# A change to a kernel

A Trainium2 kernel in raw Bass. Each change is traced through the code before it is run; then its result is given, and at the end why.

## The inputs

From the reference program:

~~~python
D_MODEL = 1024
BATCH = 1
SEQ = 1024
DEPTH = 1
D_MIX = D_MODEL
RET_HEADS = 4
RET_QK_DIM = 64
RET_V_DIM = 128
RET_QK = RET_HEADS * RET_QK_DIM
RET_WIDTH = RET_HEADS * RET_V_DIM
GDN_HEADS = 4
GDN_HEAD_DIM = 128
GDN_WIDTH = GDN_HEADS * GDN_HEAD_DIM
CONV_K = 4
CONV_CH = 3 * GDN_WIDTH
CHUNK = 128
ROPE_BASE = 10000.0
NORM_EPS = 1e-6
PEER_HEADS = 8
PEER_KEYS = 128
PEER_EXPERTS = PEER_KEYS * PEER_KEYS
PEER_QDIM = 256
PEER_HALF = PEER_QDIM // 2
PEER_TOPK = 16
PEER_BLOCK = 128
SPLITS = (RET_QK, RET_QK, RET_WIDTH, RET_WIDTH, GDN_WIDTH, GDN_WIDTH, GDN_WIDTH, GDN_WIDTH, GDN_HEADS, GDN_HEADS)
IN_COLS = sum(SPLITS)
kernel_name = 'hybrid_retention_gdn_peer'
_drawn_inputs = setup_inputs
def setup_inputs(seed: int = 0) -> dict:
    key = jax.random.key(seed)
    ks = jax.random.split(key, 16)
    f32 = jnp.float32
    def nrm(k, shape, scale):
        return jax.random.normal(k, shape, f32) * scale
    x = nrm(ks[0], (BATCH, SEQ, D_MODEL), 1.0)
    ln1_w = 1.0 + nrm(ks[1], (DEPTH, D_MODEL), 0.02)
    w_in = nrm(ks[2], (DEPTH, D_MODEL, IN_COLS), D_MODEL ** -0.5)
    ret_norm_w = 1.0 + nrm(ks[3], (DEPTH, RET_WIDTH), 0.02)
    conv_w = nrm(ks[4], (DEPTH, CONV_K, CONV_CH), CONV_K ** -0.5)
    A_log = jnp.log(jax.random.uniform(ks[5], (DEPTH, GDN_HEADS), f32, 1.0, 16.0))
    dt = jnp.exp(jax.random.uniform(ks[6], (DEPTH, GDN_HEADS), f32, np.log(1e-3), np.log(1e-1)))
    dt_bias = dt + jnp.log(-jnp.expm1(-dt))
    gdn_norm_w = 1.0 + nrm(ks[7], (DEPTH, GDN_HEAD_DIM), 0.02)
    w_out = nrm(ks[8], (DEPTH, D_MIX, D_MODEL), D_MIX ** -0.5)
    ln2_w = 1.0 + nrm(ks[9], (DEPTH, D_MODEL), 0.02)
    peer_wq = nrm(ks[10], (DEPTH, D_MODEL, PEER_HEADS * PEER_QDIM), D_MODEL ** -0.5)
    peer_keys = nrm(ks[11], (DEPTH, PEER_HEADS, 2, PEER_KEYS, PEER_HALF), PEER_HALF ** -0.5)
    peer_u = nrm(ks[12], (DEPTH, PEER_EXPERTS, D_MODEL), D_MODEL ** -0.5)
    peer_v = nrm(ks[13], (DEPTH, PEER_EXPERTS, D_MODEL), PEER_HEADS ** -0.5)
    lnf_w = 1.0 + nrm(ks[14], (D_MODEL,), 0.02)
    return {'x': x, 'ln1_w': ln1_w, 'w_in': w_in, 'ret_norm_w': ret_norm_w, 'conv_w': conv_w,
            'A_log': A_log, 'dt_bias': dt_bias, 'gdn_norm_w': gdn_norm_w, 'w_out': w_out,
            'ln2_w': ln2_w, 'peer_wq': peer_wq, 'peer_keys': peer_keys, 'peer_u': peer_u,
            'peer_v': peer_v, 'lnf_w': lnf_w}
def setup_inputs(seed=0):
    import zlib
    import numpy as np
    out = dict(_drawn_inputs(seed))
    spreads = {}
    factors = {'ret_norm_w': 43.566, 'gdn_norm_w': 40.732, 'lnf_w': 23.71, 'ln2_w': 17.854}
    for name, (base, spread) in spreads.items():
        noise = np.random.default_rng([zlib.crc32(name.encode()), seed]).standard_normal(out[name].shape)
        drawn = base * np.exp(spread * noise) if base else spread * noise
        out[name] = __import__('jax').numpy.asarray(drawn.astype(out[name].dtype))
    for name, factor in factors.items():
        out[name] = (out[name] * factor).astype(out[name].dtype)
    return out
~~~

## The kernel

This version passes the check below. Parts that the changes do not touch are left out, as marked.

~~~python
from contextlib import ExitStack
import concourse.bass as bass
import numpy as np
from concourse import mybir
ALU = mybir.AluOpType
ACT = mybir.ActivationFunctionType
AX = mybir.AxisListType.X
F32 = mybir.dt.float32
U32 = mybir.dt.uint32
P = 128
D = 1024
KT = D // P
SEQ = 1024
NCH = SEQ // P
H = 4
DV = 128
EPS = 1e-6
WB = 256
IN_BLOCKS, OUT_BLOCKS, Q_BLOCKS = 14, 4, 8
BLOCKS = IN_BLOCKS + OUT_BLOCKS + Q_BLOCKS
PH, TOPK, KEYS = 8, 16, 128
SLOTS = PH * TOPK
PAIRS = SLOTS // 2
STEPS = NCH * PAIRS
LAG = 1
RING = 10
DIAGS = 6
DOTS = 16
LEVELS = 7
LOWEST = -3.0e38
CANDS = 4 * TOPK + (TOPK - 4) * 4
# ... lines 32 to 38 stand in the diff
IN_NAMES = ("gk", "gq", "gv", "rqk", "rv", "rg", "gz")
LATE_NAMES, LATE_EVENTS = IN_NAMES[3:], ("qk_in", "vr_in", "gR_in", "gG_in")
AHEAD = {"start": (0,), "alone": (0,), "first": (0, 1), "second": ()}
def uses_of(kind):
    def projection(name, event, m=1, i=0):
# ... lines 44 to 55 stand in the diff
    xT = projection("xT0", "hT", 2, both), projection("xT1", "hT", 2, 1)
    uses = [u for pair in zip(*xT) for u in pair]
    for i, name in ((1, "gk"), (0, "gq"), (2, "gv")):
        if i == (0 if kind == "start" else 1):
# ... lines 60 to 70 stand in the diff
    mixed = own(("wT", "wT", 1, 0), ("vnew", "vnew", 1, 0), ("gdn_out", "gdn_norm", 1, 0),
                ("gdn_kv", "gdn_state", 1, 0))
    mT0, mT1 = own(("mT0", "mT", 2, 0)), own(("mT1", "mT", 2, 1))
    outs, h2T = own(("out0", "x2", 2, 0), ("out1", "x2", 2, 1)), own(("h2T0", "h2T", 2, both), ("h2T1", "h2T", 2, 1))
    rep = own(*[(f"rep{i}", "rep", 4, i) for i in range(4)])
    if kind == "start":
        uses += mT0 + mixed[1:] + mT1 + h2T + own(("q0a", "first_q", 1, 0), ("s0a", "first_s", 1, 0),
                                              ("q0b", "qT", 4, 0), ("s0b", "scores", 4, 0)) + rep
        for i in range(1, 4):
            uses += own((f"q{i}", "qT", 4, i), (f"s{i}", "scores", 4, i))
        return uses
    uses += mixed + mT0 + mT1 + outs + h2T
    for g in range(2):
        uses += own(*[(f"q{i}", "qT", 4, i) for i in (2 * g, 2 * g + 1)])
        uses += own(*[(f"s{i}", "scores", 4, i) for i in (2 * g, 2 * g + 1)])
    return uses + rep
KINDS = ("start", "alone", "first", "second")
USES = {kind: uses_of(kind) for kind in KINDS}
NUSES = {kind: len(USES[kind]) for kind in KINDS}
def started(per, n):
    return sum(per[KIND[m]] for m in range(n))
ALL_USES = [(n, *u) for n in range(NCH) for u in USES[KIND[n]]]
PLACE = {(n, u[0]): started(NUSES, n) + i for n in range(NCH) for i, u in enumerate(USES[KIND[n]])}
def last_fills():
    places = []
    for n, kind in enumerate(KIND):
        if kind == "start":
            places += [None if name in LATE_NAMES else PLACE[n, name] for name in IN_NAMES] + [None, None]
# ... lines 99 to 108 stand in the diff
def loads_of(buffer, k):
# ... lines 110 to 115 stand in the diff
        self.n, self.kind, self.pair = n, KIND[n], KIND[0:n].count("first")
        self.rows_loads = n + 1 - KIND[0:n + 1].count("second")
        self.set = int(self.kind == "second")
        self.ahead = AHEAD[self.kind]
# ... lines 120 to 131 stand in the diff
    return window(n)[1] - window(n)[0]
class Stream:
    def __init__(self, peer_turn, parts=1, known=lambda step: True):
        self.peer_turn, self.parts, self.known, self.done = peer_turn, parts, known, 0
    def __call__(self, place):
        end = min(place - 1e-6, STEPS + LAG)
        while (self.done + 1) / self.parts - 1 < end:
            if not self.known(self.done // self.parts):
                assert self.done // self.parts >= end
                break
            self.peer_turn(*(divmod(self.done, self.parts) if self.parts > 1 else (self.done,)))
            self.done += 1
def chunks(upto, route, mix):
    for n in range(-1, NCH):
        first, last = window(n)
        route(n, lambda f: upto(first + f * (last - first)))
# ... lines 148 to 156 stand in the diff
def build(nc, x, w, w_ab, keysT, uv_tab, cols, rows, head_rows, tables, rope, qdec, small, out):
    with ExitStack() as ctx:
        def sb(name, shape, dt=F32):
            return ctx.enter_context(nc.sbuf_tensor(name, [P, *shape], dt))
        def sem(name):
            return ctx.enter_context(nc.semaphore(name))
        tab = sb("tab", [TAB, P])
        ident, causal, ones = (tab[:, i, :] for i in range(3))
        level_mask = [tab[:, 3 + i, :] for i in range(LEVELS)]
        ret_decay = tab[:, 3 + LEVELS:3 + LEVELS + H, :]
# ... lines 167 to 170 left out
        lnT = sb("lnT", [2, KT])
# ... lines 172 to 178 left out
        w_ab_sb = sb("w_ab_sb", [KT, 2 * H])
        keys_sb = sb("keys_sb", [16, P])
        wbuf = [sb(f"wbuf{i}", [KT, WB]) for i in range(2)]
        acc = [sb(f"acc{i}", [D]) for i in range(2)]
        rowbuf = sb("rowbuf", [D])
        actT = sb("actT", [KT, P])
        actT_ahead = sb("actT_ahead", [KT, P])
        x_ahead = actT_ahead[:, :, :].rearrange("p k t -> p (k t)")
        qk_r = [sb(f"qk_r{i}", [2 * H, 2, 32]) for i in range(2)]
        v_r = [sb(f"v_r{i}", [H, DV]) for i in range(2)]
        gate_r = [sb(f"gate_r{i}", [H, DV]) for i in range(2)]
        gate_g = [sb(f"gate_g{i}", [H, DV]) for i in range(2)]
# ... lines 191 to 211 left out
        NT, attnT, T, TT, Pm, kbe, vb, kbT = (half(i) for i in range(8))
# ... lines 213 to 219 left out
        of_q, of_k, root = slice(64, 68), slice(68, 72), slice(72, 80)
# ... lines 221 to 224 left out
        top_v, top_if, best = piece(0, 16), piece(1, 16), piece(2, PH)
# ... lines 226 to 238 left out
        y_ps = [ctx.enter_context(nc.psum_tensor(f"y_ps{i}", [P, 512], F32)) for i in range(2)]
        per_chunk = {
            "ss1": 1, "sqrt1": 1, "rstd1": 1, "x_norm": 1, "rot": 1, "ret_qd": 1, "ret_out_ready": 1, "sqrt_ret": 1,
            "ret_mixed": 1, "conv_done": 3, "silu_conv": 3, "sq": 1, "beta_k": 1, "sp_in": 1, "exp_ab": 1,
            "ln_ab": 1, "beta_g": 1, "diff": 1, "exp_diff": 1, "small_exp": 1, "kst_scale": 1, "qd": 1,
            "kbe": 1, "T_init": 1, "gdn_ss": 1, "sqrt_gdn": 1, "mixed": 1, "ss2": 1, "sqrt2": 1, "rstd2": 1,
            "gated": PAIRS, "gelu": PAIRS, "y_sum": 2, "yss": 1, "sqrt_y": 1, "y_out": 1,
# ... lines 246 to 252 stand in the diff
        ahead_loaded, x2_loaded = sem("ahead_loaded"), sem("x2_loaded")
        const_in, x_loaded, y_stored = sem("const_in"), sem("x_loaded"), sem("y_stored")
        start_up, other_half = sem("start_up"), sem("other_half")
        w_loaded = [sem(f"w_loaded{i}") for i in range(2)]
        w_free = sem("w_free")
        early_loaded = [sem(f"early_loaded{i}") for i in range(RING)]
        uv_loaded = [sem(f"uv_loaded{i}") for i in range(RING)]
        u_used, v_used, diag_made = sem("u_used"), sem("v_used"), sem("diag_made")
        mix_chain, peer_chain = sem("mix_chain"), sem("peer_chain")
        late_in, rope_loaded = sem("late_in"), sem("rope_loaded")
# ... lines 263 to 268 stand in the diff
        def filled(eng, name, c):
            eng.wait_ge(full, PLACE[c.n, name] + 1)
            return bank[PLACE[c.n, name] % BANKS]
        def follows(eng, name, n):
            if n > 0:
                eng.wait_ge(*event_before(name, n))
        def chosen(n, g):
            return sum(len(groups) for groups in GROUPS[0:n]) + g + 1
        def group_of(n, pair):
            return next((g for g, (a, _) in enumerate(GROUPS[n]) if a * TOPK // 2 == pair), None)
# ... lines 279 to 286 stand in the diff
        def weight_home(k):
            i = int(BUFFER[k][-1])
            if BUFFER[k][0] == "w":
                return wbuf[i][:, :, :], w_loaded[i]
            return uv[i][:, :, :].rearrange("p z (k c) -> p (z k) c", c=WB), early_loaded[i]
        block = ctx.enter_context(nc.Block())
        @block.sync
        def _(sp):
            sp.dma_start(rowbuf[:, :], x[0]).then_inc(x_loaded, 16)
            sp.dma_start(ident, tables[:, 0, :]).then_inc(first_in, 16)
            sp.dma_start(lnT[:, :, :], cols[:, 0:2 * KT].rearrange("p (z k) -> p z k", z=2)).then_inc(first_in, 16)
            loads = [0]
            def weights(blocks):
                for b in blocks:
                    k = loads[0]
                    loads[0] += 1
                    if earlier(k) is not None:
                        sp.wait_ge(*consumed(earlier(k)))
                    into, loaded = weight_home(k)
                    sp.dma_start(into, w[b]).then_inc(loaded, 16)
            weights(range(2))
            for dst, src in ((w_ab_sb[:, :, :], w_ab), (headsb[:, :], head_rows.partition_broadcast(P)),
                             (conv_w[:, :, :], cols[:, 2 * KT:2 * KT + 48].rearrange("p (c j) -> p c j", j=4)),
                             (tab[:, 1:, :], tables[:, 1:, :]), (normw[:, :], cols[:, 2 * KT + 48:])):
                sp.dma_start(dst, src).then_inc(const_in, 16)
            for n in range(NCH):
# ... lines 313 to 316 left out
                if c.kind == "first":
                    sp.dma_start(x_ahead, x[n + 1]).then_inc(ahead_loaded, 16)
                if c.kind != "second":
# ... lines 320 to 324 left out
                if n + 1 < NCH and KIND[n + 1] != "second":
# ... lines 326 to 328 left out
        def _(pool):
# ... lines 330 to 347 left out
        def _(pe):
            pe.wait_ge(first_in, 16 * N_FIRST)
            mm, tr = nc.tensor.matmul, nc.tensor.transpose
            def peer_turn(step):
# ... lines 352 to 359 left out
                for z in range(2):
                    for j in range(2):
                        i = 2 * s + j
                        done = mm(y_ps[z][64 * j:64 * j + 64, :], diag[:, i % DIAGS, :],
                                  uv[i % RING][:, 1, 512 * z:512 * z + 512], start=(s % PAIRS == 0),
                                  stop=(s % PAIRS == PAIRS - 1), skip_group_check=True)
                done.then_inc(v_used, 1)
            upto = Stream(peer_turn)
            used, blk = [0], [0]
            def take(n, name):
                u = used[0]
                assert ALL_USES[u][:2] == (n, name), (ALL_USES[u], n, name)
                used[0] += 1
                if u >= BANKS:
                    of, _, taken, _, i, ahead = ALL_USES[u - BANKS]
                    pe.wait_ge(*event(taken, of + ahead, i))
                return bank[u % BANKS]
            def given(ins):
                ins.then_inc(full, 1)
# ... lines 379 to 383 left out
            def weight_block():
                k = blk[0]
                blk[0] += 1
                at_, loaded = weight_home(k)
                pe.wait_ge(loaded, 16 * loads_of(BUFFER[k], k))
                return at_
            def project(n, name, product, sources, between):
                banks = [take(n, name + "+" * a) for a in range(len(sources))]
                for half_ in range(2):
                    wb = weight_block()
                    for b, src in zip(banks, sources):
# ... lines 395 to 397 left out
                        elif src is sources[-1]:
                            last.then_inc(w_free, 1)
# ... lines 400 to 405 left out
            def cols_product(b, half_, wb, src):
                for i in range(2):
                    o = P * (2 * half_ + i)
                    for k in range(KT):
                        last = mm(b[:, o:o + P], wb[:, k, P * i:P * i + P], src[:, k, :],
                                  start=(k == 0), stop=(k == KT - 1))
                return last
            def by_head(n, name, lhs, rhs):
                b = take(n, name)
                for h in range(H):
                    last = mm(b[:, P * h:P * h + P], lhs[:, h, :], rhs[:, h, :], start=True, stop=True)
                given(last)
            def all_rows(n, name, rhs):
                given(mm(take(n, name)[:, :], ones, rhs.rearrange("p h t -> p (h t)"), start=True, stop=True))
            def late_products():
                for i in range(4):
                    if i >= 2:
                        pe.wait_ge(*event(LATE_EVENTS[i - 2], 0))
                    for half_ in range(2):
                        wb = weight_block()
                        for k in range(KT):
                            last = mm(y_ps[i % 2][:, WB * half_:WB * half_ + WB], actT[:, k, :], wb[:, k, :],
                                      start=(k == 0), stop=(k == KT - 1))
                            if k == KT - 1:
                                last.then_inc(late_made if half_ else w_free, 1)
                            yield
                blocks = []
                for i in range(4):
                    if i % 2 == 0:
                        pe.wait_ge(*event(LATE_EVENTS[2 + i // 2], 0))
                    if i == 0:
                        pe.wait_ge(*event("mT", 0, 0))
                    blocks.append(weight_block())
                    for k in range(KT // 2):
                        out_product(blocks, i, k)
                        yield
                pe.wait_ge(*event("mT", 0, 1))
                for i in range(4):
                    for k in range(KT // 2, KT):
                        last = out_product(blocks, i, k)
                        if k == KT - 1:
                            last.then_inc(late_made if i % 2 else w_free, 1)
                        yield
# ... lines 449 to 454 stand in the diff
                for i, t in enumerate(tiles):
                    last = mm(b[:, P * i:P * i + P], qT[:, t, :], keys_sb[:, t, :], start=True, stop=True)
                given(last)
            def sub_scores(n, which):
                for j in which:
                    pe.wait_ge(*event("qT", n, j))
# ... lines 461 to 469 stand in the diff
                    for j in range(2):
                        if n == 0 and j == 1:
                            pe.wait_ge(other_half, 1)
                        transposes(n, f"xT{j}" + "+" * a,
                                   lambda i: rows_in[:, P * (4 * j + i):P * (4 * j + i) + P], 4)
                def gate_product(a, src):
                    b = take(n, "ab" + "+" * a)
# ... lines 477 to 489 stand in the diff
                for name in names:
                    project(n, name, cols_product if name in ("gq", "gk", "gv") else rows_product, projected, between)
                    if n == 0 and name == "gk":
                        pe.wait_ge(const_in, 16 * N_CONST)
                        gate_product(0, actT)
# ... lines 495 to 506 stand in the diff
                given(mm(take(n, "gc")[:, 0:H], causal, st[:, 20:24], start=True, stop=True))
                all_rows(n, "gc_row", T[:, :, :])
                pe.wait_ge(*event("sq", n))
                b = take(n, "ss")
                for i in range(2 * H):
                    last = mm(b[:, i:i + 1], norms[:, i, :], ones[:, 0:1], start=True, stop=True)
                given(last)
# ... lines 514 to 520 left out
                transposes(n, "vT", lambda i: conv[:, 8 + i, :], 4)
                turn()
                pe.wait_ge(*event("kbT", n))
                by_head(n, "kk", conv[:, 4:8, :], kbT)
# ... lines 525 to 530 left out
                def ret_scores():
                    pe.wait_ge(*event("ret_qd", n))
                    b = take(n, "ret_s")
                    for h in range(H):
                        last = mm(b[:, P * h:P * h + P], retT[:, 2 + h // 2, :], ret_qz[:, h, :], start=True, stop=True)
                    given(last)
                def ret_out():
                    pe.wait_ge(*event("ret_s", n))
                    pe.wait_ge(*event("vr_in", n))
                    follows(pe, "ret_state", n)
                    b = take(n, "ret_out")
                    for h in range(H):
                        last = mm(b[:, P * h:P * h + P], ret_s[:, h, :], v_r[c.set][:, h, :], start=True, stop=(n == 0))
# ... lines 544 to 558 left out
                for i in range(1, LEVELS):
                    pe.wait_ge(*(event("inv_TT", n, 0) if i == 1 else event("inv_T", n, i - 2)))
# ... lines 561 to 565 left out
                    pe.wait_ge(*event("inv_TT", n, i - 1))
# ... lines 567 to 571 left out
                if n == 0:
                    pe.wait_ge(*event("ret_mixed", n))
                    mixed_transposes(0)
                pe.wait_ge(*event("inv_TT", n, LEVELS - 1))
# ... lines 576 to 600 left out
                pe.wait_ge(*event("mixed", n))
# ... lines 602 to 607 left out
                else:
                    pe.wait_ge(*event("ret_mixed", n))
# ... lines 610 to 652 left out
            def route(n, at):
                if n == 0:
                    rest_of_queries(at)
                elif n > 0:
                    steps = iter(range(1, 5))
# ... lines 658 to 669 left out
        def _(act):
            A = nc.scalar.activation
            def peer_turn(step):
                if step < STEPS:
# ... lines 674 to 676 left out
                    for j in range(2):
                        made = A(gated[:, step % 2, j, :], stack, ACT.Copy, scale=gate[n % 2][:, j, pair:pair + 1])
                    made.then_inc(S["gated"], 1)
                    act.wait_ge(u_used, 2 * step + 2)
                    d0 = 2 * step % DOTS
                    A(gelu[:, step % 2, :], dots[:, d0:d0 + 2], ACT.Gelu).then_inc(S["gelu"], 1)
# ... lines 683 to 686 left out
                    for j in range(2):
                        made = A(diag[:, (2 * step + j) % DIAGS, :], gated[:, step % 2, j, :], ACT.Copy,
                                 scale=gelu[:, step % 2, j:j + 1])
                    made.then_inc(diag_made, 1)
                if step % PAIRS == LAG and step > LAG:
                    finish(step // PAIRS - 1)
            def finish(n):
                act.wait_ge(*event("y_sum", n, 1))
                A(h2[n % 2][:, 0, :], acc[n % 2][:, :], ACT.Square, accum_out=st[:, 60:61]).then_inc(S["yss"], 1)
                act.wait_ge(*event("yss", n))
                A(st[:, 59:60], st[:, 60:61], ACT.Sqrt, bias=eps_col[:, 0:1], scale=1.0 / D).then_inc(S["sqrt_y"], 1)
                act.wait_ge(*event("y_out", n))
                act.dma_start(out[n], acc[n % 2][:, :]).then_inc(y_stored, 16)
            upto = Stream(peer_turn)
            def heads(ap):
                return ap[:, :].rearrange("p (h t) -> p h t", t=P)
            def put(name, use, dst, c, f=ACT.Copy, **kw):
                A(dst, heads(filled(act, use, c)), f, **kw).then_inc(S[name], 1)
            def columns(name, use, dst, scale, c):
                b = filled(act, use, c)
                for i in range(4):
                    last = A(dst(i), b[:, P * i:P * i + P], ACT.Copy, scale=scale(i))
                last.then_inc(S[name], 1)
            def inputs(c, at):
                n, ahead = c.n, c.ahead
                at(0.14)
                if n == 0:
                    act.wait_ge(start_up, 3)
                    A(st[:, 84:85], eps_col[:, 0:1], ACT.Sqrt)
                mine = slice(0, D // 2 if n == 0 else D)
                junk = actT[:, :, :].rearrange("p k t -> p (k t)")
                for a in ahead:
# ... lines 719 to 721 left out
                    else:
                        act.wait_ge(x_loaded, 16 * c.rows_loads)
                    A(junk, x_ahead if a else rowbuf[:, :], ACT.Square, accum_out=st[:, 61 * a:61 * a + 1]
                      ).then_inc(S["ss1"], 1)
                for a in ahead:
# ... lines 727 to 733 stand in the diff
                    A(rows_in[:, mine], rows_in[:, mine], ACT.Copy, scale=st[:, 61 * a + 2:61 * a + 3]
# ... lines 735 to 741 stand in the diff
                        columns("hT", f"xT{j}" + "+" * a, lambda i: (actT_ahead if a else actT)[:, 4 * j + i, :],
                                lambda i: lnT[:, 0, 4 * j + i:4 * j + i + 1], c)
                if n == 0:
                    for dst, src in ((ret_qdec[:, :, :], qdec), (smalls[:, :], small),
                                     (keys_sb[:, :, :], keysT), (lnf_row[:, :], rows.partition_broadcast(P))):
                        act.dma_start(dst, src).then_inc(late_in, 16)
                    act.wait_ge(const_in, 16 * N_CONST)
                    A(exp_a[:, :], a_log, ACT.Exp).then_inc(start_up, 1)
                def gates_in():
                    for a in ahead:
                        A(ab[a][:, :, :].rearrange("p a h -> p (a h)"), filled(act, "ab" + "+" * a, c)[:, 0:2 * H], ACT.Copy
                          ).then_inc(S["ab_in"], 1)
                at(first + 0.02)
                if n > 0:
                    gates_in()
                done = [0]
                def take_in(name, use, sets, f=ACT.Copy):
# ... lines 759 to 765 stand in the diff
                    take_in(f"conv_in{j}", use, [x_[:, 4 * j:4 * j + 4, 3:P + 3] for x_ in conv_in])
                    if n == 0 and use == "gk":
                        gates_in()
                        softplus(c)
                if c.kind == "start":
                    return
                follows(act, "ret_qd", n)
# ... lines 773 to 778 stand in the diff
                take_in("gG_in", "gz", [x_[:, :, :] for x_ in gate_g], ACT.Silu)
            def late_in_(i):
                into = (qk_r[0][:, :, :, :].rearrange("p (a h) z d -> p a (h z d)", a=4), v_r[0][:, :, :],
                        gate_r[0][:, :, :], gate_g[0][:, :, :])[i]
                act.wait_ge(late_made, i + 1)
                A(into, heads(y_ps[i % 2]), ACT.Copy if i < 2 else ACT.Silu).then_inc(S[LATE_EVENTS[i]], 1)
            def softplus(c):
                act.wait_ge(*event("ab_in", c.n))
                act.wait_ge(*event("sp_in", c.n))
                A(st[:, 8:12], st[:, 4:8], ACT.Exp)
                A(st[:, 12:16], ab[c.set][:, 1, :], ACT.Exp, scale=-1.0).then_inc(S["exp_ab"], 1)
                act.wait_ge(*event("exp_ab", c.n))
# ... lines 791 to 796 stand in the diff
                def roots():
                    b = filled(act, "ss", c)
                    A(st[:, root][:, 0:H], b[:, 0:H], ACT.Sqrt, bias=eps_col[:, 1:2], scale=float(DV))
                    A(st[:, root][:, H:2 * H], b[:, H:2 * H], ACT.Sqrt, bias=eps_col[:, 0:1]).then_inc(S["norm_in"], 1)
                def decays():
                    act.wait_ge(*event("diff", n))
                    A(cmask[:, :, :], cmask[:, :, :], ACT.Exp)
                    A(st[:, 36:44], st[:, 44:52], ACT.Exp).then_inc(S["exp_diff"], 1)
                    put("E", "gc_row", expg[:, :, :], c, ACT.Exp)
# ... lines 806 to 812 left out
                A(norms[:, :, :], conv[:, 0:8, :], ACT.Square).then_inc(S["sq"], 1)
# ... lines 814 to 824 left out
                turn()
                turn()
                turn()
                if n == 0:
                    late_in_(0)
# ... lines 830 to 835 stand in the diff
                        late_in_(i // 2)
                    turn()
                    if i == 3 + later:
                        act.wait_ge(*event("ret_out_ready", n))
                        A(st[:, 28:32], mv[:, :, 1], ACT.Sqrt, bias=eps_col[:, 0:1]).then_inc(S["sqrt_ret"], 1)
                    turn()
                def mixed_in(j):
                    columns("mT", f"mT{j}", lambda i: (actT if n > 0 else actT_ahead)[:, 4 * j + i, :],
                            lambda i: normw[:, H * j + i * (1 - j):H * j + i * (1 - j) + 1], c)
                if n == 0:
# ... lines 846 to 851 stand in the diff
                put("vnew", "vnew", vnew[:, :, :], c)
                if n == 0:
                    A(st[:, 84:85], eps_col[:, 0:1], ACT.Sqrt)
                turn()
                b = filled(act, "gdn_out", c)
                for h in range(H):
                    last = A(qdT[:, h, :], b[:, P * h:P * h + P], ACT.Square, scale=st[:, of_q][:, h:h + 1],
# ... lines 859 to 861 left out
                A(st[:, 32:36], st[:, 52:56], ACT.Sqrt, bias=eps_col[:, 0:1], scale=1.0 / DV).then_inc(S["sqrt_gdn"], 1)
# ... lines 863 to 871 left out
                for j in range(2 if n > 0 else 1):
                    columns("h2T", f"h2T{j}", lambda i: actT[:, 4 * j + i, :],
# ... lines 874 to 876 left out
                A(rowbuf[:, :], acc[n % 2][:, :], ACT.Square, accum_out=st[:, 0:1]).then_inc(S["ss2"], 1)
                act.wait_ge(*event("ss2", n))
                A(st[:, 1:2], st[:, 0:1], ACT.Sqrt, bias=eps_col[:, 0:1], scale=1.0 / D).then_inc(S["sqrt2"], 1)
# ... lines 880 to 884 left out
                if n == 0:
                    two(c, "first_q", "q0a", qT[:, 0:2, :])
# ... lines 887 to 897 left out
            def two(c, name, use, dst, scale=1.0):
                A(dst, heads(filled(act, use, c))[:, 0:2, :], ACT.Copy, scale=scale).then_inc(S[name], 1)
# ... lines 900 to 906 left out
            def gates(n, g):
                act.wait_ge(gate_in, chosen(n, g))
                some = slice(*GROUPS[n][g])
                A(best[:, some, :], best[:, some, :], ACT.Exp).then_inc(gate_exp, 1)
            def route(n, move):
                waiting = [((a + 0.8 * (z - a)) / PH, g) for g, (a, z) in enumerate(GROUPS[n])] if n > 0 else []
                if n == 0:
                    waiting = [(0.22, 1), (0.45, 2), (0.90, 3)]
                def at(f):
                    while waiting and waiting[0][0] <= f:
                        place, g = waiting.pop(0)
                        move(place)
                        gates(n, g)
                    move(f)
# ... lines 921 to 948 left out
        def _(dve):
# ... lines 950 to 983 left out
            upto = Stream(peer_turn, 2, lambda step: step >= STEPS or step < chosen_pairs[0])
# ... lines 985 to 988 left out
            def heads(ap):
                return ap[:, :].rearrange("p (h t) -> p h t", t=P)
# ... lines 991 to 999 left out
            def mix(c, turn):
# ... lines 1001 to 1007 left out
                def convolve(part):
                    dve.wait_ge(*event(f"conv_in{part}", n))
                    for j in range(4):
                        for i in range(4 * part, 4 * part + 4):
                            src, dst = conv_in[c.set][:, i, j:j + P], conv[:, i, :]
# ... lines 1013 to 1031 left out
                def log_decays():
                    link(V.tensor_copy(st[:, 44:48], filled(dve, "gc", c)[:, 0:H]))
                    V.tensor_copy(st[:, 3:4], st[:, 44:45]).then_inc(S["gc_in"], 1)
# ... lines 1035 to 1038 left out
                    V.tensor_tensor(st[:, 48:52], heads(b)[:, :, P - 1], st[:, 44:48], ALU.subtract).then_inc(S["diff"], 1)
# ... lines 1040 to 1048 left out
                dve.wait_ge(*event("norm_in", n))
# ... lines 1050 to 1063 left out
                V.tensor_tensor(kbe[:, :, :], heads(b), by_head(st[:, 36:40]), ALU.mult).then_inc(S["kbe"], 1)
                V.tensor_tensor(kst[:, :, :], heads(b), by_head(st[:, 40:44]), ALU.mult).then_inc(S["kst"], 1)
                V.tensor_tensor(vb[:, :, :], heads(filled(dve, "vT", c)), by_head(st[:, 24:28]), ALU.mult
                                ).then_inc(S["vb"], 1)
                turn()
                V.tensor_tensor(NT[:, :, :], heads(filled(dve, "kk", c)), cmask[:, :, :], ALU.mult).then_inc(S["NT"], 1)
                dve.wait_ge(*event("NT", n))
# ... lines 1071 to 1074 left out
                dve.wait_ge(*event("E", n))
# ... lines 1076 to 1081 left out
                def ret_rotations():
# ... lines 1083 to 1086 left out
                    q1, q2 = qk_r[c.set][:, :, 0, :], qk_r[c.set][:, :, 1, :]
# ... lines 1088 to 1125 left out
                def ret_group_norm():
# ... lines 1127 to 1134 left out
                    dve.wait_ge(*event("gR_in", n))
                    V.tensor_tensor(rowbuf[:, 0:512], ret_s[:, :, :].rearrange("p h d -> p (h d)"),
                                    gate_r[c.set][:, :, :].rearrange("p h d -> p (h d)"), ALU.mult
                                    ).then_inc(S["ret_mixed"], 1)
# ... lines 1139 to 1143 left out
                V.tensor_copy(T[:, :, :], heads(filled(dve, "T1", c))).then_inc(S["inv_TT"], 1)
                turn()
                for i in range(1, LEVELS):
# ... lines 1147 to 1153 left out
                    V.tensor_tensor(TT[:, :, :], TT[:, :, :], heads(filled(dve, f"R{i}", c)), ALU.subtract
                                    ).then_inc(S["inv_TT"], 1)
# ... lines 1156 to 1164 left out
                dve.wait_ge(*event("gG_in", n))
# ... lines 1166 to 1172 left out
                V.tensor_copy(st[:, 3:4], st[:, 28:29]).then_inc(S["mixed"], 1)
# ... lines 1174 to 1177 left out
                for j in range(2):
                    turn()
                    turn()
                    if n == 0:
                        dve.wait_ge(late_made, 5 + j)
                        made = y_ps[j]
                    else:
                        made = filled(dve, f"out{j}", c)
                    V.tensor_tensor(x2[:, 512 * j:512 * j + 512], made[:, :],
# ... lines 1187 to 1198 left out
                for _ in range(3):
                    turn()
            def route(n, at):
                ahead = Chunk(n + 1).ahead if n + 1 < NCH else ()
                def reciprocals():
                    for a in ahead:
                        dve.wait_ge(*event("sqrt1", n + 1 + a))
                        V.reciprocal(st[:, 61 * a + 2:61 * a + 3], st[:, 61 * a + 1:61 * a + 2]).then_inc(S["rstd1"], 1)
                if n < 0:
                    reciprocals()
                    other = slice(D // 2, D)
                    dve.wait_ge(*event("rstd1", 0))
                    V.tensor_scalar(rowbuf[:, other], rowbuf[:, other], st[:, 2:3], None, ALU.mult).then_inc(other_half, 1)
                    dve.wait_ge(first_in, 16 * N_FIRST)
# ... lines 1213 to 1219 stand in the diff
                    before, here = costs[0] - cost, costs[0]
                    at(here / (2 * costs[1]))
                    if before < early * 2 * costs[1] <= here:
                        reciprocals()
                def top16(tiles, src, vals, index, cost):
                    for o in (0, 8):
                        for t in tiles:
                            last = V.max(vals(t)[:, o:o + 8], src(t))
                        link(last)
                        piece(cost)
                        for t in tiles:
                            last = V.max_index(index(t)[:, o:o + 8], vals(t)[:, o:o + 8], src(t))
                        if o == 0:
                            for t in tiles[:len(tiles) // 2]:
                                V.match_replace(src(t), vals(t)[:, 0:8], src(t), LOWEST)
                            piece(1.5 * cost)
                            for t in tiles[len(tiles) // 2:]:
                                last = V.match_replace(src(t), vals(t)[:, 0:8], src(t), LOWEST)
                        link(last)
                        piece(cost if o else 0.7 * cost)
                for g, (a, z) in enumerate(GROUPS[n]):
# ... lines 1241 to 1246 left out
                    halves, mine, here4 = slice(2 * a, 2 * z), slice(TOPK * a, TOPK * z), slice(52, 52 + nh)
# ... lines 1248 to 1251 left out
                    heads4 = slice(a, z)
# ... lines 1253 to 1276 left out
                    for part in range(2):
# ... lines 1278 to 1280 left out
                        index = top_if[:, halves, :].rearrange("p (h z) k -> p h z k", z=2)[:, :, part, :]
# ... lines 1282 to 1287 left out
                    for q, j, into, of in quarters:
                        places = [sel[of, part, mine].rearrange("p (s q) -> p q s", q=2)[:, q, :] for part in range(2)]
# ... lines 1290 to 1323 left out
    of = np.array([[2 * j + p // 64 for j in range(2)] for p in range(P)])
# ... lines 1325 to 1358 left out
~~~

## The check

Each version is built for the chip and then run in the instruction-level simulator with its race detector on. The run must end, and the outputs must be finite and agree with the reference within bounds. A version can fail by a data race, a semaphore race, a deadlock, NaN or inf, wrong values, a read of memory that it has not written, or a refusal by the build. The simulator fills memory that was never written with NaN and refuses most reads of bytes that still belong to an earlier tile.

## Change 1, to the kernel above

~~~diff
--- before.py
+++ after.py
@@ -32,7 +32,7 @@
 TAB = 1 + 1 + 1 + LEVELS + H
 BANKS = 6
 KIND = ["start", "alone"] + ["first", "second"] * ((NCH - 2) // 2)
-GROUPS = [[(0, 1), (1, 2), (2, 4), (4, PH)] if n == 0 else [(0, 2), (2, 4), (4, PH)] if n < 3 else [(0, 3), (3, PH)]
+GROUPS = [[(0, 1), (1, 2), (2, 4), (4, PH)] if n == 0 else [(0, 2), (2, 4), (4, PH)] if n in (1, 2, 4, 6, 7) else [(0, 3), (3, PH)]
           for n in range(NCH)]
 EARLY = ["w0", "w1"] + [f"uv{i}" for i in (8, 9, 0, 1, 2, 3, 4, 5, 6, 7)]
 BUFFER = [EARLY[k % len(EARLY)] for k in range(BLOCKS)]
@@ -44,12 +44,18 @@
         ahead = AHEAD[kind]
         return [(name + "+" * a, event, m, i, a) for a in ahead]
     def own(*uses):
-        return [(*u, 0) for u in uses]
+        return [(*u, 0)[0:5] for u in uses]
+    def gates(name):
+        if kind != "first" or name is None:
+            return []
+        half_in, whole_in = {"r": ("gR_half", "gR_in"), "g": ("gG_half", "gG_in")}["r" if name[0] == "r" else "g"]
+        return [(name, half_in, 1, 0)] if name[2] == "0" else [(name, whole_in, 1, 0, 1)]
     def level(i):
         steps = {1: own(("retT", "retT", 1, 0)), 2: own(("ret_s", "ret_s", 1, 0)),
                  3: own(("ret_out", "ret_norm", 1, 0), ("ret_kv", "ret_state", 1, 0))}
         if kind == "start":
             steps = {level + 1: names for level, names in steps.items()}
+        steps = {i: steps.get(i, []) + own(*gates({1: "gz0", 3: "gz1"}.get(i)))}
         return (own((f"P{i}", "inv_P", LEVELS - 1, i - 1)) + steps.get(i, [])
                 + own((f"Q{i}", "inv_T", LEVELS - 1, i - 1), (f"R{i}", "inv_TT", LEVELS, i)))
     both = int(kind == "start")
@@ -60,11 +66,11 @@
             uses += projection("ab", "ab_in")
         uses += projection(name, f"conv_in{i}")
     if kind != "start":
-        for name, event in zip(LATE_NAMES, LATE_EVENTS):
+        for name, event in zip(LATE_NAMES[0:2 if kind == "first" else 4], LATE_EVENTS):
             uses += projection(name, event)
-    uses += own(("gc", "gc_in", 1, 0), ("gc_row", "E", 1, 0), ("ss", "norm_in", 1, 0),
+    uses += own(("gc", "gc_in", 1, 0), ("gc_row", "E", 1, 0), ("ss", "norm_in", 1, 0), *gates("rg0"),
                 ("kT", "kst", 1, 0), ("qk", "attn", 1, 0), ("beta_row", "kbT", 1, 0),
-                ("vT", "vb", 1, 0), ("kk", "NT", 1, 0),
+                ("vT", "vb", 1, 0), ("kk", "NT", 1, 0), *gates("rg1"),
                 ("T1", "inv_TT", LEVELS, 0))
     for i in range(1, LEVELS):
         uses += level(i)
@@ -99,10 +105,18 @@
             places += [PLACE[n, name] for name in ("q0b", "q1", "q2", "q3")]
             continue
         if kind != "second":
-            places += [PLACE[n, name + "+" * (kind == "first")] for name in IN_NAMES]
+            places += [PLACE[n, name + "+" * (kind == "first")] for name in IN_NAMES[0:5]]
+            places += [PLACE[n, name + "1" * (kind == "first")] for name in IN_NAMES[5:7]]
         places += [PLACE[n, name] for name in ("out0", "out1", "q0", "q1", "q2", "q3")]
     return places
-LAST_FILL = last_fills()
+def even_fills():
+    places = []
+    for n, kind in enumerate(KIND):
+        if kind != "second":
+            places += [None] * 5 + [PLACE[n, name + "0"] if kind == "first" else None for name in IN_NAMES[5:7]]
+        places += [None] * 6
+    return places
+LAST_FILL, EVEN_FILL = last_fills(), even_fills()
 BUFFER += [f"w{k % 2}" for k in range(BLOCKS, 2 * len(LAST_FILL))]
 def earlier(k):
     return max((i for i in range(k) if BUFFER[i] == BUFFER[k]), default=None)
@@ -110,6 +124,7 @@
     return sum(b == buffer for b in BUFFER[0:k + 1])
 LAST_EARLY = {i: max((k for k, b in enumerate(BUFFER) if b == f"uv{i}"), default=None) for i in range(RING)}
 FILL = {4: 4, 5: 2, 7: 8, 8: 2, **{mark: 4 for mark in range(9, 21)}, 21: 3, 22: 3, 23: 10}
+GATE_FILL = {3: 5, 4: 5, 5: 6, 6: 5, 7: 5, 8: 6, 9: 6, 10: 5, 11: 5, 13: 6, 14: 5, 15: 5}
 FIRST_Q = IN_BLOCKS + OUT_BLOCKS
 class Chunk:
     def __init__(self, n):
@@ -120,12 +135,13 @@
 PIECES = ([2, 2.3, 1.7, 1, 1.6, 1.2, 2, 1.5]
           + [1.2, 0.8, 0.7, 0.8, 1.3, 0.8, 1.2, 0.8, 0.7, 0.8, 0.5, 0.8] + [0.6, 0.8, 1.4, 0.6]
           + [1.15, 1.15, 1.15, 1.15] + [0.8, 0.8] + [1.15, 1.15, 1.15, 1.15])
-WINDOW = {"first": (16, 14), "second": (12, 8), None: (12, 8)}
+GATED = [p + 0.45 * (i in GATE_FILL) for i, p in enumerate(PIECES)]
+WINDOW = {"first": (20, 14), "second": (10, 11), None: (10, 10)}
 def window(n):
     if n < 0:
         return -1, -1
     if n < 3:
-        return ((-3, 22), (55, 83), (118, 138))[n]
+        return ((-3, 22), (55, 82), (119, 140))[n]
     before, after = WINDOW[KIND[n + 1] if n + 1 < NCH else None]
     return PAIRS * n - before, PAIRS * n + after
 def length(n):
@@ -148,9 +164,10 @@
         upto(last)
         if n + 1 < NCH:
             span, mark = window(n + 1)[0] - last, [0]
+            pieces = GATED if KIND[n + 1] == "first" else PIECES
             def turn():
                 mark[0] += 1
-                upto(last + span * sum(PIECES[0:mark[0]]) / sum(PIECES))
+                upto(last + span * sum(pieces[0:mark[0]]) / sum(pieces))
             mix(Chunk(n + 1), turn)
             assert mark[0] == len(PIECES), (n, mark)
     upto(STEPS + LAG)
@@ -246,7 +263,7 @@
         }
         for _, e, m, _, _ in USES["start"] + USES["alone"]:
             per_chunk[e] = m
-        S = {e: sem(e) for e in per_chunk}
+        S = {e: sem(e) for e in (*per_chunk, "gR_half", "gG_half")}
         gate_in, gate_exp, routed, weighed = sem("gate_in"), sem("gate_exp"), sem("routed"), sem("weighed")
         full = sem("bank_full")
         late_made = sem("late_made")
@@ -263,6 +280,8 @@
         N_FIRST, N_CONST, N_LATE = 2, 5, 4
         first_in = sem("first_in")
         def event(name, n, i=0):
+            if name in ("gR_half", "gG_half"):
+                return S[name], KIND[0:n].count("first") + 1
             return S[name], n * per_chunk[name] + i + 1 - (name == "wT")
         def event_before(name, n):
             return S[name], n * per_chunk[name]
@@ -279,8 +298,10 @@
         def consumed(k):
             if k == FIRST_Q:
                 return full, PLACE[0, "q0a"] + 1
+            if k % 2 == 0 and EVEN_FILL[k // 2] is not None:
+                return full, EVEN_FILL[k // 2] + 1
             if k % 2 == 0:
-                return w_free, k // 2 + 1 - (k > FIRST_Q)
+                return w_free, EVEN_FILL[0:k // 2 + 1].count(None) - (k > FIRST_Q)
             if LAST_FILL[k // 2] is None:
                 return late_made, k // 2 - 2
             return full, LAST_FILL[k // 2] + 1
@@ -449,6 +470,17 @@
             def out_product(blocks, i, k):
                 return mm(y_ps[i // 2][:, WB * (i % 2):WB * (i % 2) + WB], actT_ahead[:, k, :], blocks[i][:, k, :],
                           start=(k == 0 and i % 2 == 0), stop=(k == KT - 1), skip_group_check=True)
+            def gates_late(c):
+                n = c.n
+                for name in ("rg0", "rg1", "gz0", "gz1"):
+                    b = take(n, name)
+                    wb = weight_block()
+                    for a, src in enumerate((actT, actT_ahead)):
+                        for k in range(KT):
+                            last = mm(b[:, WB * a:WB * a + WB], src[:, k, :], wb[:, k, :], start=(k == 0), stop=(k == KT - 1))
+                            if k == KT - 1 and a:
+                                given(last)
+                            yield
             late = late_products()
             def scores_of(n, name, tiles):
                 b = take(n, name)
@@ -461,9 +493,10 @@
                     scores_of(n, f"s{j}", range(4 * j, 4 * j + 4))
             def inputs(c, at):
                 n = c.n
-                names = IN_NAMES[0:3] if c.kind == "start" else IN_NAMES
+                names = IN_NAMES[0:{"start": 3, "first": 5}.get(c.kind, 7)]
                 projected = [actT, actT_ahead][0:len(c.ahead)]
-                at(0.22 if n < 2 else 0.26)
+                early = 0 if n < 2 else 7 / length(n - 1)
+                at(early or 0.22)
                 for a in c.ahead:
                     pe.wait_ge(*event("x_norm", n + a))
                     rows_in = x_ahead if a else rowbuf
@@ -477,13 +510,13 @@
                     for k in range(KT):
                         last = mm(b[:, 0:2 * H], src[:, k, :], w_ab_sb[:, k, :], start=(k == 0), stop=(k == KT - 1))
                     given(last)
-                first = 0.25 if n < 2 else 0.29
+                first = 0.25 if n < 2 else 8 / length(n - 1)
                 at(first)
                 for a, src in zip(c.ahead, projected):
                     pe.wait_ge(*event("hT", n + a, 1))
                     if n > 0:
                         gate_product(a, src)
-                products, done = 14 * len(projected), [0]
+                products, done = 2 * len(names) * len(projected), [0]
                 def between():
                     done[0] += 1
                     at(first + (1 - first) * done[0] / products)
@@ -495,12 +528,16 @@
             def mix(c, dealt):
                 n = c.n
                 marks = [0]
+                of_gates = gates_late(c)
                 def turn():
                     dealt()
                     marks[0] += 1
                     if n == 0:
                         for _ in range(FILL.get(marks[0], 0)):
                             next(late)
+                    if c.kind == "first":
+                        for _ in range(GATE_FILL.get(marks[0], 0)):
+                            next(of_gates)
                 turn()
                 turn()
                 pe.wait_ge(*event("beta_g", n))
@@ -727,7 +764,7 @@
                     act.wait_ge(*event("ss1", n + a))
                     A(st[:, 61 * a + 1:61 * a + 2], st[:, 61 * a:61 * a + 1], ACT.Sqrt, bias=eps_col[:, 0:1], scale=1.0 / D
                       ).then_inc(S["sqrt1"], 1)
-                at(0.20 if n < 2 else 0.24)
+                at(0.20 if n < 2 else 6.3 / length(n - 1))
                 for a in ahead:
                     rows_in = x_ahead if a else rowbuf[:, :]
                     act.wait_ge(*event("rstd1", n + a))
@@ -735,7 +772,7 @@
                       ).then_inc(S["x_norm"], 1)
                 if n == 0:
                     act.wait_ge(first_in, 16 * N_FIRST)
-                first = 0.25 if n < 2 else 0.29
+                first = 0.25 if n < 2 else 8 / length(n - 1)
                 at(first - 0.02)
                 for a in ahead:
                     for j in range(2 if n > 0 else 1):
@@ -759,7 +796,7 @@
                     done[0] += 1
                     for a in ahead:
                         ready = done[0] - (0.25 if len(ahead) > 1 and a == 0 else 0)
-                        at(first + (1 - first) * min(1, (ready + 0.15) / 7))
+                        at(first + (1 - first) * min(1, (ready + 0.15) / (5 if c.kind == "first" else 7)))
                         put(name, use + "+" * a, sets[a], c, f)
                 follows(act, "conv_done", n)
                 for j, use in ((1, "gk"), (0, "gq"), (2, "gv")):
@@ -773,6 +810,8 @@
                 take_in("qk_in", "rqk", [x_[:, :, :, :].rearrange("p (a h) z d -> p a (h z d)", a=4) for x_ in qk_r])
                 follows(act, "ret_state", n)
                 take_in("vr_in", "rv", [x_[:, :, :] for x_ in v_r])
+                if c.kind == "first":
+                    return
                 follows(act, "ret_mixed", n)
                 take_in("gR_in", "rg", [x_[:, :, :] for x_ in gate_r], ACT.Silu)
                 follows(act, "mixed", n)
@@ -791,6 +830,13 @@
                 A(st[:, 16:20], st[:, 8:12], ACT.Ln, bias=1.0).then_inc(S["ln_ab"], 1)
             def mix(c, turn):
                 n = c.n
+                def gates_block(name, into, signal):
+                    b = filled(act, name, c)
+                    half_ = slice(2 * int(name[2]), 2 * int(name[2]) + 2)
+                    for a in c.ahead:
+                        made = A(into[a][:, half_, :], heads(b)[:, 2 * a:2 * a + 2, :], ACT.Silu)
+                        if a or signal[3:] == "in":
+                            made.then_inc(S[signal], 1)
                 def conv_silu(j, place):
                     act.wait_ge(*event("conv_done", n, place))
                     A(conv[:, 4 * j:4 * j + 4, :], conv[:, 4 * j:4 * j + 4, :], ACT.Silu).then_inc(S["silu_conv"], 1)
@@ -830,6 +876,13 @@
                 turn()
                 later = int(n == 0)
                 for i in range(1, LEVELS):
+                    if c.kind == "first" and i == 1:
+                        follows(act, "ret_mixed", n)
+                        gates_block("rg0", gate_r, "gR_half")
+                        gates_block("rg1", gate_r, "gR_in")
+                    if c.kind == "first" and i == 3:
+                        follows(act, "mixed", n)
+                        gates_block("gz0", gate_g, "gG_half")
                     if i == 1 + later:
                         put("retT", "retT", retT[:, :, :], c)
                     if n == 0 and i in (3, 5):
@@ -846,6 +899,8 @@
                     mixed_in(0)
                 if n > 0:
                     put("wT", "wT", wT[:, :, :], c, scale=-1.0)
+                if c.kind == "first":
+                    gates_block("gz1", gate_g, "gG_in")
                 if n == 0:
                     late_in_(3)
                 turn()
@@ -1213,7 +1268,7 @@
                     half_columns(0, "xT1", "hT")
                     return
                 costs, some = [0, 37.9], [0]
-                early = 0.22 if n > 0 else 0.37
+                early = 5.9 / length(n) if n > 0 else 0.37
                 def piece(cost):
                     cost *= len(some) / 4
                     costs[0] += cost
~~~

### Trace

1. Hunks in order.
- GROUPS: chunks 4, 6 and 7 get three groups.
- `own` keeps an optional fifth field. `gates` adds `rg0`, `rg1`, `gz0`, `gz1` for kind "first" only, and `level` places gz0 and gz1.
- "first" projects five names. rg0 sits after `ss`, rg1 between `kk` and `T1`.
- `even_fills` and `LAST_FILL` give the weight-buffer consumption marks.
- GATE_FILL, GATED, WINDOW and the `pieces` choice set pacing.
- New semaphores are `gR_half` and `gG_half`, with an `event` special case. `consumed` gets an even branch.
- PE gets `gates_late`, a five-name input and fillers in `turn`.
- ACT has new fractions, an early return in `inputs`, and `gates_block` at levels 1 and 3 and after wT.
- DVE has a new `early`.

2. Shapes. One weight block is [P, 8, 256]. `gates_late` writes `b[:, 0:256]` from actT and `b[:, 256:512]` from actT_ahead, which is 512 fp32 and one 2 KiB bank. ACT reads `heads(b)[:, 2 * a:2 * a + 2, :]` into `into[a][:, half_, :]`, with heads 0-1 from rg0 and 2-3 from rg1. Weight order rg0, rg1, gz0, gz1 matches the old half order. The layout is right. A group opened in columns 256-511 clears bits of the bank, but the group in 0-255 is already complete and its data stays.

3. Semaphore counts. `gR_half`: `a or signal[3:] == "in"` gives one increment (a=1) per first chunk, and `event` returns firsts before n, plus one. For n=2 that is 1, for n=4 it is 2. `gR_in`: both a=0 and a=1 increment, so chunk 2 lifts it from 2 to 4. rg1's release is `event("gR_in", n + 1)`, which is 4. Counts agree.

4. Filler count. Marks 3,4,5 give 5+5+6=16. Marks 6,7,8 give 16, 9,10,11 give 16, and 13,14,15 give 16. The total of 64 equals 4 x 2 x 8, so no StopIteration and no remainder.

5. Weight release. For the even block of rg in chunk 2, EVEN_FILL holds PLACE of rg0, and `given(last)` raises `full` for it. For the other even blocks, `project` or, in chunk 0, `late_products` raises `w_free` (`FIRST_Q` apart); the count of None entries drops exactly the two gate entries per first chunk. That closes the `w_free` arithmetic.

6. Does `full` stay in place order? rg0 is taken at mark 3 and given at mark 5, and uses after it in USES can be given first. Then a kT fill would raise `full` to PLACE[rg0]+1, and kT's own reader needs one more fill. For vT, rg0's own `given` can supply that one, provided mark 5 is the turn right after vT. Lines 514-520 are left out, so the exact interleaving is not settled here. The question for ACT's read of rg0 is whether something later than this wait orders it. ACT reads only at level 1, after several turns, so this is at most a secondary suspicion.

7. Bank reuse, first trip (chunk 2). With p = PLACE of rg0, the USES line gives rg0 = p, kT = p+1, qk = p+2, beta_row = p+3, vT = p+4, kk = p+5, rg1 = p+6, T1 = p+7. BANKS is 6, so rg1 lands in rg0's bank. `take(n, "rg1")` looks up `ALL_USES[u - BANKS]`, which is rg0, and PE executes `pe.wait_ge` on `event("gR_half", 2)`, value 1. T1 comes after rg1 in USES, and `take` asserts that order, so PE cannot issue T1 before this wait is met.

8. Who supplies `gR_half`? Only ACT's `gates_block("rg0", gate_r, "gR_half")`, inside `for i in range(1, LEVELS)` under `i == 1`. In ACT's program it stands after `turn()` three times, `late_in_(0)` for n=0, and one more `turn()` before `later`. Its own `follows(act, "ret_mixed", n)` concerns earlier chunks only and closes.

9. Which turn is the last one before the loop? Late product 0 takes 16 yields, and FILL gives 4+2+8+2 at marks 4, 5, 7, 8. Products 1 and 2 take marks 9-12 and 13-16 and are read by ACT at i = 3 and 5. With two turns per level that makes ACT's pre-loop turn mark 8. PIECES has the same split, 8 entries and then 12. DVE has `V.tensor_copy(T[:, :, :], heads(filled(dve, "T1", c)))`, then `turn()`, then its level loop; by the same split that turn is mark 8. Lines 1147-1164, which would confirm two turns per level on DVE, are left out.

10. Does ACT's mark 8 contain a peer step? For n=2, `window(2)[0] - window(1)[1]` = 119-82 = 37. PIECES sums to 37.9, and twelve additions of 0.45 make GATED 43.3. Entry 7 is 1.5+0.45 = 1.95, so mark 8 spans 1.95 x 37 / 43.3 = 1.67 steps. At least one whole step falls in it. For n=4 the span is 246-206 = 40, giving 1.80.

11. What does that step wait for? ACT's `peer_turn` has `act.wait_ge(u_used, 2 * step + 2)`. The dot products come from the two-part stream on DVE, `Stream(peer_turn, 2, ...)`. Its body is left out, but that stream deals both parts of step s when s < end, the same limit as ACT's. So DVE deals this step in its own mark 8, behind the T1 copy.

12. The circle for chunk 2:
- PE waits for `gR_half` at rg1, with T1 behind it.
- DVE waits for T1 before its mark 8 step.
- ACT waits for that step's `u_used` before it can read rg0 and raise `gR_half`.

ACT's queue is strict FIFO, as the Trainium skill's PSUM page states, and no engine can bypass its own wait. Could the diag ring relieve it? No. With DIAGS 6 it holds three steps, and PE stopped before its later turns only adds another `v_used` wait for ACT.

13. Remaining places. gz0 and gz1 are seven or more places from each other. R1 reuses rg1's bank and waits for `gR_in`, which ACT raises before retT, so it would close by itself. actT is overwritten by mT only after `gates_block("gz1", ...)`, whose `filled` follows PE's last read. The DVE reads of gate_r and gate_g wait for `gR_in` and `gG_in`. The SP wait before reloading x_ahead is left out.

14. Weighing. Arithmetic, layout and counts hold. The bank distance of exactly six between rg0 and rg1, with rg0's release placed after ACT's pre-loop turn, makes a wait cycle in chunk 2 on every schedule. The `full` reordering of step 6 is only possible trouble. The one reserve is the hidden increment of `u_used` and the hidden DVE turns. The forecast is a hang in the first "first" chunk.

Verdict before the run: it deadlocks (chance of passing: 22 in 100).

### Result

The version failed with a data race.

~~~text
RaceCondition: Single-core race (core 0)
WRITE(wbuf0) without proper synchronization with prior op READ(wbuf0) which is PE instruction #1742, but this WRITE is only synchronized with PE instructions through #1733. The current op is SDMA packets on HWDGE queue of SP (qSPDynamicHW) engines 0,1,2,3,4,5,6,7,8,9,10,11,12,13,14,15 (#80 on engine 0).
Prior Instruction I-6681 :  PE Matmult out=[dt.float32@bank2_set:[[512, 128], [1, 256]]] in=[dt.float32@wbuf0_set+1280:[[2048, 128], [1, 256]], dt.float32@actT_set+640:[[1024, 128], [1, 128]]] start_tensor_calc=False stop_tensor_calc=False tile_size=(128, 128) tile_position=(0, 0) 
Current Instruction I-188 :  SP DMACopy wait:S[bank_full]>=141 out=[dt.float32@wbuf0_set:[[2048, 128], [1, 2048]]] in=[dt.float32@w_set+3145728:[[2048, 128], [1, 2048]]] queue=qSPDynamicHW mode=Copy oob_is_err=True cce_op=AluOpType.bypass single_packet=False ant_dge_precooked=True  update:S[w_loaded0]+=16
~~~

## Trying a fix

Step 6 saw the slip but tested only the ACT read. `full` counts fills, not places. With PLACE of `rg0` at 140, kT's `given` brings `bank_full` to 141 while `rg0` still has its k = 5 matmul (#1742) to come. The SP load of `gz0` waits only for that 141, which covers PE through #1733, and overwrites `wbuf0`. `EVEN_FILL` set it off; odd blocks and ACT's `filled` share it. Completion needs its own in-order count: `late_made` ends at 6 after chunk 0 and can continue.

Behind it, bank reuse closes circles: `rg1` waits for `rg0` (step 12), R2 six places after `gz0` waits for `gG_half`, and P5 six after `gz1` waits for `gG_in`, raised only after wT. ACT must read earlier.

~~~diff
--- before.py
+++ after.py
@@ -286,6 +286,12 @@
         def event_before(name, n):
             return S[name], n * per_chunk[name]
+        def filling(place):
+            n, name = ALL_USES[place][0:2]
+            of_gates = ("rg0", "rg1", "gz0", "gz1")
+            if name in of_gates:
+                return late_made, 6 + 4 * KIND[0:n].count("first") + of_gates.index(name) + 1
+            return full, place + 1
         def filled(eng, name, c):
-            eng.wait_ge(full, PLACE[c.n, name] + 1)
+            eng.wait_ge(*filling(PLACE[c.n, name]))
             return bank[PLACE[c.n, name] % BANKS]
         def follows(eng, name, n):
@@ -300,10 +306,10 @@
                 return full, PLACE[0, "q0a"] + 1
             if k % 2 == 0 and EVEN_FILL[k // 2] is not None:
-                return full, EVEN_FILL[k // 2] + 1
+                return filling(EVEN_FILL[k // 2])
             if k % 2 == 0:
                 return w_free, EVEN_FILL[0:k // 2 + 1].count(None) - (k > FIRST_Q)
             if LAST_FILL[k // 2] is None:
                 return late_made, k // 2 - 2
-            return full, LAST_FILL[k // 2] + 1
+            return filling(LAST_FILL[k // 2])
         def weight_home(k):
             i = int(BUFFER[k][-1])
@@ -479,6 +485,8 @@
                         for k in range(KT):
                             last = mm(b[:, WB * a:WB * a + WB], src[:, k, :], wb[:, k, :], start=(k == 0), stop=(k == KT - 1))
+                            if k == 0 and a == 0:
+                                given(last)
                             if k == KT - 1 and a:
-                                given(last)
+                                last.then_inc(late_made, 1)
                             yield
             late = late_products()
@@ -871,4 +879,7 @@
                 turn()
                 turn()
+                if c.kind == "first":
+                    follows(act, "ret_mixed", n)
+                    gates_block("rg0", gate_r, "gR_half")
                 turn()
                 if n == 0:
@@ -878,10 +889,5 @@
                 for i in range(1, LEVELS):
                     if c.kind == "first" and i == 1:
-                        follows(act, "ret_mixed", n)
-                        gates_block("rg0", gate_r, "gR_half")
                         gates_block("rg1", gate_r, "gR_in")
-                    if c.kind == "first" and i == 3:
-                        follows(act, "mixed", n)
-                        gates_block("gz0", gate_g, "gG_half")
                     if i == 1 + later:
                         put("retT", "retT", retT[:, :, :], c)
@@ -889,4 +895,9 @@
                         late_in_(i // 2)
                     turn()
+                    if c.kind == "first" and i == 2:
+                        follows(act, "mixed", n)
+                        gates_block("gz0", gate_g, "gG_half")
+                    if c.kind == "first" and i == 4:
+                        gates_block("gz1", gate_g, "gG_in")
                     if i == 3 + later:
                         act.wait_ge(*event("ret_out_ready", n))
@@ -900,6 +911,4 @@
                 if n > 0:
                     put("wT", "wT", wT[:, :, :], c, scale=-1.0)
-                if c.kind == "first":
-                    gates_block("gz1", gate_g, "gG_in")
                 if n == 0:
                     late_in_(3)
~~~

The first matmul of a gate block now raises `full`, so that count follows place order, and the last raises `late_made`, which frees the buffer and admits ACT. No semaphore is added. ACT reads `rg0` before its third bare turn, `gz0` inside level 2 and `gz1` inside level 4, ahead of the turns that would close a circle. The risk is left-out DVE order: Q4 and R4 now reuse the banks of `ret_out` and `ret_kv`, so a late `ret_norm` or `ret_state` could still deadlock. Chance of passing: 57 in 100.

The patched version passed the check.

The run met no race and no deadlock; the patched version was not run on a chip. The patch cures the fault and keeps the change, but ACT now waits for `rg0`, `gz0` and `gz1` before turns that used to precede those reads. "bank reuse closes circles" holds from printed lines for P5; those at `rg1` and R2 guess at left-out turns. No run tested those moves alone.

## Why change 1 failed

A wait for a fill's place plus one proves that fill only if no fill of a later place can raise the count while that fill is unfinished and the wait has not passed. The rule comes from the code: `filled` and `consumed` both wait for a place plus one. Before the change no fill was spread over turns in which later fills ran `given`. On a chip nothing orders the DMA after the 11 remaining products, so weights could be overwritten before use.

A second rule lies behind it: a bank's read must not stand after work that needs the bank's next use. P5 waits for `gG_in`, yet ACT raised it only after wT, which PE makes after P5.

The trace in hindsight. Step 5 is the false closure: "`given(last)` raises `full` for it". It assumed that the value belonged to `rg0`. Step 6 then saw that `kT` can raise `full` first, but tested only PSUM readers such as ACT and called it "at most a secondary suspicion". SP's `sp.wait_ge(*consumed(earlier(k)))` uses the same count and was never joined to it. Step 14 repeats the error: its statement that the counts hold is false of `full`, and the reordering that it calls "only possible trouble" was the reported fault.

The cycle of steps 7 to 12 was not reached by the failing run, and the placing of ACT's and DVE's turns rests on left-out lines, so "on every schedule" was too strong. The patched version reads `rg0` before ACT's third bare turn, which opens that cycle if it exists. Step 13 compared gz0 and gz1 with each other and looked up R1, but not R2 and P5, the uses six places after them; at P5 the printed lines do close a circle. Its reason for the mT overwrite also trusted `filled` on the shared count; what stood in front of that read was ACT's earlier wait for `wT`.

To carry over. When a product is spread over turns among other products that raise the same counting semaphore, check that fills complete in the order that numbers them. Do so for every waiter on that count, including the DMA that reloads the source buffer as well as the reader of the result. Then find the next use of each bank and check that the read which frees it does not depend on that use.
